# A change to a kernel

A Trainium2 kernel in Tile. Each change is traced through the code before it is run; then its result is given, and at the end why.

## The reference

~~~python
import jax
import jax.numpy as jnp
from jax import lax
import numpy as np
D_MODEL = 1024
BATCH = 1
SEQ = 2048
DEPTH = 1
N_MIXERS = 2
N_HEADS = 16
HEAD_DIM = D_MODEL // N_HEADS
KV_LATENT = D_MODEL // 4
IDX_HEADS = 8
IDX_DIM = 64
TOPK_MAX = 256
Q_BLOCK = 128
POOL_WINDOWS = (2, 4, 8, 16)
POOL_GROUPS = len(POOL_WINDOWS)
POOL_GROUP_DIM = D_MODEL // POOL_GROUPS
D_FF = -(-(8 * D_MODEL) // (3 * 256)) * 256
Q_COLS = N_HEADS * HEAD_DIM
QIDX_COLS = IDX_HEADS * IDX_DIM
A_IN_DIM = Q_COLS + KV_LATENT + QIDX_COLS + IDX_DIM + IDX_HEADS
N_A_LAYERS = (DEPTH + N_MIXERS - 1) // N_MIXERS
N_B_LAYERS = DEPTH // N_MIXERS
DEEPNORM_ALPHA = (2 * DEPTH) ** 0.25
DEEPNORM_BETA = (8 * DEPTH) ** -0.25
LN_EPS = 1e-5
RMS_EPS = 1e-6
kernel_name = 'hybrid_dsa_pool_deepnorm'
def alibi_slopes(n_heads):
    return jnp.exp2(-8.0 * jnp.arange(1, n_heads + 1, dtype=jnp.float32) / n_heads)
def layer_norm(x, g, b):
    xf = x.astype(jnp.float32)
    mu = jnp.mean(xf, axis=-1, keepdims=True)
    var = jnp.mean(jnp.square(xf - mu), axis=-1, keepdims=True)
    y = (xf - mu) * lax.rsqrt(var + LN_EPS)
    return (y * g.astype(jnp.float32) + b.astype(jnp.float32)).astype(x.dtype)
def rms_norm(x, g):
    xf = x.astype(jnp.float32)
    y = xf * lax.rsqrt(jnp.mean(jnp.square(xf), axis=-1, keepdims=True) + RMS_EPS)
    return (y * g.astype(jnp.float32)).astype(x.dtype)
def to_blocks(t, n_blocks):
    t = t.reshape((t.shape[0], n_blocks, Q_BLOCK) + t.shape[2:])
    return jnp.swapaxes(t, 0, 1)
def sparse_indexer_attention(h, w_in, w_uk, w_uv, kv_norm_g, w_o):
    bsz, seq, _ = h.shape
    topk = min(TOPK_MAX, seq // 4)
    n_blocks = seq // Q_BLOCK
    proj = h @ w_in
    offs = [Q_COLS, Q_COLS + KV_LATENT, Q_COLS + KV_LATENT + QIDX_COLS,
            Q_COLS + KV_LATENT + QIDX_COLS + IDX_DIM]
    q, c_kv, q_idx, k_idx, w_idx = jnp.split(proj, offs, axis=-1)
    q = q.reshape(bsz, seq, N_HEADS, HEAD_DIM)
    c_kv = rms_norm(c_kv, kv_norm_g)
    q_lat = jnp.einsum('blhd,hcd->blhc', q, w_uk) * (HEAD_DIM ** -0.5)
    q_idx = q_idx.reshape(bsz, seq, IDX_HEADS, IDX_DIM) * (IDX_DIM ** -0.5)
    w_idx = w_idx * (IDX_HEADS ** -0.5)
    slopes = alibi_slopes(N_HEADS)
    key_pos = jnp.arange(seq, dtype=jnp.int32)
    q_pos = key_pos.reshape(n_blocks, Q_BLOCK)
    def block(args):
        ql, qi, wi, qp = args
        rel = jax.nn.relu(jnp.einsum('bqhd,bsd->bqhs', qi, k_idx))
        score = jnp.einsum('bqh,bqhs->bqs', wi, rel).astype(jnp.float32)
        causal = key_pos[None, :] <= qp[:, None]
        score = jnp.where(causal[None], score, -jnp.inf)
        _, sel = lax.top_k(score, topk)
        valid = sel <= qp[None, :, None]
        c_sel = jax.vmap(lambda cb, ib: cb[ib])(c_kv, sel)
        logits = jnp.einsum('bqhc,bqkc->bhqk', ql, c_sel).astype(jnp.float32)
        dist = (qp[None, :, None] - sel).astype(jnp.float32)
        logits = logits - slopes[None, :, None, None] * dist[:, None]
        logits = jnp.where(valid[:, None], logits, -jnp.inf)
        p = jax.nn.softmax(logits, axis=-1).astype(c_sel.dtype)
        return jnp.einsum('bhqk,bqkc->bqhc', p, c_sel)
    o_lat = lax.map(block, (to_blocks(q_lat, n_blocks), to_blocks(q_idx, n_blocks),
                            to_blocks(w_idx, n_blocks), q_pos))
    o_lat = jnp.swapaxes(o_lat, 0, 1).reshape(bsz, seq, N_HEADS, KV_LATENT)
    o = jnp.einsum('blhc,hcd->blhd', o_lat, w_uv).reshape(bsz, seq, Q_COLS)
    return o @ w_o
def multiscale_pool_mixer(h, w_in, w_grp, scale, w_o):
    bsz, seq, _ = h.shape
    u = (h @ w_in).reshape(bsz, seq, POOL_GROUPS, POOL_GROUP_DIM)
    uf = u.astype(jnp.float32)
    cs = jnp.concatenate([jnp.zeros_like(uf[:, :1]), jnp.cumsum(uf, axis=1)], axis=1)
    end = jnp.arange(1, seq + 1, dtype=jnp.int32)[:, None]
    win = jnp.array(POOL_WINDOWS, dtype=jnp.int32)[None, :]
    start = jnp.maximum(end - win, 0)
    count = (end - start).astype(jnp.float32)
    g_idx = jnp.arange(POOL_GROUPS, dtype=jnp.int32)[None, :]
    mean = (cs[:, 1:] - cs[:, start, g_idx]) / count[None, :, :, None]
    pooled = (mean - uf).astype(h.dtype)
    y = jnp.einsum('blgc,gcd->blgd', pooled, w_grp).reshape(bsz, seq, D_MODEL) * scale
    return y @ w_o
def swiglu_ffn(h, w_gu, w_down):
    gate, up = jnp.split(h @ w_gu, 2, axis=-1)
    return (jax.nn.silu(gate) * up) @ w_down
def setup_inputs(seed: int = 0) -> dict:
    key = jax.random.key(seed)
    ks = jax.random.split(key, 17)
    nrm = jax.random.normal
    f32 = jnp.float32
    d = D_MODEL
    return {
        'x': nrm(ks[0], (BATCH, SEQ, d), f32),
        'a_w_in': nrm(ks[1], (N_A_LAYERS, d, A_IN_DIM), f32) * d ** -0.5,
        'a_w_uk': nrm(ks[2], (N_A_LAYERS, N_HEADS, KV_LATENT, HEAD_DIM), f32) * KV_LATENT ** -0.5,
        'a_w_uv': nrm(ks[3], (N_A_LAYERS, N_HEADS, KV_LATENT, HEAD_DIM), f32) * KV_LATENT ** -0.5,
        'a_kv_norm_g': 1.0 + 0.02 * nrm(ks[4], (N_A_LAYERS, KV_LATENT), f32),
        'a_w_o': nrm(ks[5], (N_A_LAYERS, Q_COLS, d), f32) * (Q_COLS ** -0.5) * DEEPNORM_BETA,
        'b_w_in': nrm(ks[6], (N_B_LAYERS, d, d), f32) * d ** -0.5,
        'b_w_grp': nrm(ks[7], (N_B_LAYERS, POOL_GROUPS, POOL_GROUP_DIM, POOL_GROUP_DIM), f32) * POOL_GROUP_DIM ** -0.5,
        'b_scale': 1.0 + 0.1 * nrm(ks[8], (N_B_LAYERS, d), f32),
        'b_w_o': nrm(ks[9], (N_B_LAYERS, d, d), f32) * (d ** -0.5) * DEEPNORM_BETA,
        'f_w_gu': nrm(ks[10], (DEPTH, d, 2 * D_FF), f32) * d ** -0.5,
        'f_w_down': nrm(ks[11], (DEPTH, D_FF, d), f32) * (D_FF ** -0.5) * DEEPNORM_BETA,
        'ln_mix_g': 1.0 + 0.02 * nrm(ks[12], (DEPTH, d), f32),
        'ln_mix_b': 0.02 * nrm(ks[13], (DEPTH, d), f32),
        'ln_ffn_g': 1.0 + 0.02 * nrm(ks[14], (DEPTH, d), f32),
        'ln_ffn_b': 0.02 * nrm(ks[15], (DEPTH, d), f32),
    }
def reference(x, a_w_in, a_w_uk, a_w_uv, a_kv_norm_g, a_w_o, b_w_in, b_w_grp, b_scale, b_w_o,
              f_w_gu, f_w_down, ln_mix_g, ln_mix_b, ln_ffn_g, ln_ffn_b):
    h = x
    for i in range(DEPTH):
        j = i // N_MIXERS
        if i % N_MIXERS == 0:
            mix = sparse_indexer_attention(h, a_w_in[j], a_w_uk[j], a_w_uv[j], a_kv_norm_g[j], a_w_o[j])
        else:
            mix = multiscale_pool_mixer(h, b_w_in[j], b_w_grp[j], b_scale[j], b_w_o[j])
        h = layer_norm(DEEPNORM_ALPHA * h + mix, ln_mix_g[i], ln_mix_b[i])
        h = layer_norm(DEEPNORM_ALPHA * h + swiglu_ffn(h, f_w_gu[i], f_w_down[i]), ln_ffn_g[i], ln_ffn_b[i])
    return h
_drawn_inputs = setup_inputs
def setup_inputs(seed=0):
    import zlib
    import numpy as np
    out = dict(_drawn_inputs(seed))
    spreads = {}
    factors = {'a_kv_norm_g': 8.0,
     'ln_mix_g': 2.771,
     'ln_ffn_g': 8.252,
     'ln_ffn_b': 8.229,
     'ln_mix_b': 6.164}
    for name, (base, spread) in spreads.items():
        noise = np.random.default_rng([zlib.crc32(name.encode()), seed]).standard_normal(out[name].shape)
        drawn = base * np.exp(spread * noise) if base else spread * noise
        out[name] = jnp.asarray(drawn.astype(out[name].dtype))
    for name, factor in factors.items():
        out[name] = (out[name] * factor).astype(out[name].dtype)
    return out
~~~

## The kernel

This version passes the check below. Parts that the changes do not touch are left out, as marked.

~~~python
# ... lines 1 to 6 stand in the diff
from concourse import mybir
from concourse.masks import make_identity
F32 = mybir.dt.float32
F32R = mybir.dt.float32r
F16 = mybir.dt.float16
BF16 = mybir.dt.bfloat16
I32 = mybir.dt.int32
U16 = mybir.dt.uint16
I16 = mybir.dt.int16
I8 = mybir.dt.int8
AF = mybir.ActivationFunctionType
ALU = mybir.AluOpType
AX = mybir.AxisListType
PSUM = bass.MemoryType.PSUM
DRAM = bass.MemoryType.DRAM
P = 128
D = 1024
T = 2048
KT = D // P
H = 16
HD = 64
NPAIR = H // 2
C = 256
IH = 8
TOPK = 256
DFF = 2816
NFF = DFF // P
NB = T // P
QUART = 512
NQUART = T // QUART
BPQ = QUART // P
ALPHA = 2.0 ** 0.25
NEG = -1.0e30
OFF_Q, OFF_C, OFF_QI, OFF_KI, OFF_WI = 0, 1024, 1280, 1792, 1856
WCOLS = 1056
XB = 8
NSM, NAQ, NPT = 14, 2, 4
PIECES, AHEAD = {1: 2, 2: 2}, {1: 2, 2: 1}
EARLY = 0, 5, 8
NEV, NRL, NRAW = 3, 2, 2
# ... lines 47 to 52 stand in the diff
    return [(0, n)] if n <= 512 else [(0, 512), (512, n - 512)]
def wide(n):
    if n == 640:
        c = 384
    elif n <= 1024:
        return [(0, n)]
    else:
        c = {1152: 768, 1280: 768, 1408: 896, 1536: 768, 1664: 768, 1792: 896}.get(n, 1024)
    return [(0, c), (c, n - c)]
def trunk(tc, x, w_in, w_uk, w_uv, kv_g, w_o, w_gu, w_down, lm_g, lm_b, lf_g, lf_b, out, stop=99):
    nc = tc.nc
    store = nc.scalar
    es = ExitStack()
    cst = es.enter_context(tc.tile_pool(name="cst", bufs=1))
    dram = es.enter_context(tc.tile_pool(name="dram", bufs=1, space=DRAM))
    class Banks:
        def __init__(self, name, **tags):
            self.tags = tags
            self.name = name
        def __enter__(self):
            self.cm = tc.tile_pool(name=self.name, bufs=1, space=PSUM, reuse_waits="tile")
            self.pool = self.cm.__enter__()
            return self
        def __exit__(self, *a):
            return self.cm.__exit__(*a)
        def __call__(self, tag):
            n, w = self.tags[tag]
            return self.pool.tile([P, 512 * w], F32, name=tag, tag=tag, bufs=n)
    ident = cst.tile([P, P], F32, name="ident")
    make_identity(nc, ident)
    phalf = cst.tile([P, BPQ], F32, name="phalf")
# ... lines 84 to 98 stand in the diff
    ks = dram.tile([NPAIR, 2, P, T], F32, name="ks")
    vs = dram.tile([T, D], F32, name="vs")
    os_ = dram.tile([NPAIR, P, T], F32, name="os_")
    rsd = dram.tile([NB, H, P], F32, name="rsd")
    hs = dram.tile([T, D], F32, name="hs")
    ht = [dram.tile([KT, P, QUART], F32, name=f"ht{q}") for q in range(NQUART)]
    gs = [dram.tile([NFF // 2, P, T // 2], F32, name=f"gs{i}") for i in range(7)]
    wkv = dram.tile([4, 2, P, D], F32, name="wkv")
    xs = dram.tile([NQUART, KT, 2, P, QUART], F32, name="xs")
    class Two:
        def __init__(self, first, second):
            self.first, self.second = first, second
        def tile(self, shape, dt, **k):
            return (self.first if k.get("tag") in ("wh", "wl", "wr", "hx01", "hx11", "s2", "s3") else self.second).tile(shape, dt, **k)
    def f(ap):
        return ap.bitcast(F32)
    def col(t, i):
        return t[:, i:i + 1]
    def split_lo(lo, src, hi, eng=None):
        (eng or nc.vector).tensor_tensor(out=lo, in0=src, in1=f(hi), op=ALU.subtract)
    def rsqrt_small(pool, var, eps, scale, tag, w=1, eng=nc.vector):
        v, y, t, z = (pool.tile([P, w], F32, name=tag + c, tag=tag + c, bufs=3) for c in "vytz")
        eng.tensor_scalar(out=v, in0=var, scalar1=scale, scalar2=eps, op0=ALU.mult, op1=ALU.add)
        nc.gpsimd.tensor_tensor(out=y, in0=v, in1=phalf[:, :w], op=ALU.pow)
        if w == 1:
            nc.vector.scalar_tensor_tensor(t, y, v, y, op0=ALU.mult, op1=ALU.mult)
        else:
            eng.tensor_tensor(out=t, in0=y, in1=y, op=ALU.mult)
            eng.tensor_tensor(out=t, in0=t, in1=v, op=ALU.mult)
        eng.tensor_scalar(out=t, in0=t, scalar1=-0.5, scalar2=1.5, op0=ALU.mult, op1=ALU.add)
        eng.tensor_tensor(out=z, in0=t, in1=y, op=ALU.mult)
        return z
    def wview(t, dims):
        n = int(np.prod(dims))
        pat = {2: "p (a b) -> p a b", 3: "p (a b c) -> p a b c"}[len(dims)]
        return t[:, :n].rearrange(pat, **dict(zip("abc", dims)))
    def load_split(pool, tag, dims, loads, nraw=NRAW, nhi=NHI, nlo=NLO, cols=WCOLS):
        raw = pool.tile([P, cols], F32, name=tag + "raw", tag=tag + "raw", bufs=nraw)
        hi = pool.tile([P, cols], F32R, name=tag + "hi", tag=tag + "hi", bufs=nhi)
        lo = pool.tile([P, cols], F32R, name=tag + "lo", tag=tag + "lo", bufs=nlo)
# ... lines 139 to 141 left out
        nc.gpsimd.tensor_scalar(out=hi[:, :n], in0=raw[:, :n], scalar1=1.0, scalar2=1.0, op0=ALU.mult, op1=ALU.mult)
        split_lo(lo[:, :n], raw[:, :n], hi[:, :n], nc.gpsimd)
        return wview(hi, dims), wview(lo, dims)
    def transposed(pool, bk, tag, src, t0, bufs, natbufs=2, nat=None, spill=None):
        his, los = [], []
        for kt in range(KT):
            if nat is not None:
                if kt % 4 == 0:
                    for a in range(BPQ):
                        nc.sync.dma_start(out=nat[a][:, kt * P:(kt + 4) * P], in_=src[t0 + a * P:t0 + (a + 1) * P, kt * P:(kt + 4) * P])
                xn = [nat[a][:, kt * P:(kt + 1) * P] for a in range(BPQ)]
            else:
                xt = pool.tile([P, BPQ, P], F32, name=tag + "n", tag=tag + "n", bufs=natbufs)
                nc.sync.dma_start(out=xt, in_=src[t0:t0 + QUART, kt * P:(kt + 1) * P].rearrange("(a p) c -> p a c", p=P))
                xn = [xt[:, a, :] for a in range(BPQ)]
            tp = bk("tp")
            for a in range(BPQ):
# ... lines 159 to 179 left out
    def mm3(o, terms):
        n = len(terms)
        for i, (lh, ll, rh, rl) in enumerate(terms):
# ... lines 183 to 197 left out
    def kv_weights():
        for i, w in enumerate((w_uk, w_uv)):
            u3 = w.rearrange("h (kt p) d -> p kt h d", p=P)
            for g in range(2):
                raw, hi, lo = S[7 + g][:, :D], S[9][:, :D].bitcast(F32R), S[10][:, :D].bitcast(F32R)
# ... lines 203 to 210 left out
        lo = pp.tile([P, WCOLS], F32R, name="wlo", tag="wlo", bufs=NLO)
# ... lines 212 to 214 left out
    def evac(pe, o, scale, dst, tok):
        hi, lo = (pe.tile([P, QUART], F32R, name=t, tag=t, bufs=NEV) for t in ("evh", "evl"))
        nc.scalar.activation(hi, o, AF.Copy, scale=scale)
        nc.vector.scalar_tensor_tensor(lo, o, scale, f(hi), op0=ALU.mult, op1=ALU.subtract)
# ... lines 219 to 226 left out
    def index_part(pp, pq, pe, bk, st, t):
        t0 = t * QUART
        tok = slice(t0, t0 + QUART)
        n0 = 8 if t == 1 else 12
        xx = transposed(pp, bk, "x", x, t0, XB, nat=[S[b] for b in range(n0, n0 + 4)], spill=xs[t] if t in (1, 2) else None)
        xh, xl = xx
        kst = st["kst"]
# ... lines 234 to 243 left out
        halves = [load_split(pp, "w", (4, C + IH), [
# ... lines 245 to 248 left out
        st["ct"] = cth, ctl
        cs = []
        ss = pq.tile([P, BPQ], F32, name="ss", tag="ss", bufs=2)
        for a in range(BPQ):
            sl = slice(a * P, (a + 1) * P)
            cb = bk("mm")
            mm3(cb[:, :C + IH], [(xh[k][:, sl], xl[k][:, sl], halves[k // 4][0][:, k % 4, :], halves[k // 4][1][:, k % 4, :]) for k in range(KT)])
# ... lines 256 to 258 left out
            nc.gpsimd.tensor_scalar(out=st["wi"][t * BPQ + a], in0=c[:, C:C + IH], scalar1=float(np.float32(IH ** -0.5)), scalar2=1.0, op0=ALU.mult, op1=ALU.mult)
            sq = pq.tile([P, C], F32, name="sq", tag="cn", bufs=2)
            nc.scalar.activation(sq, c[:, :C], AF.Square, accum_out=col(ss, a))
        rs = rsqrt_small(pq, ss, 1e-6, 1.0 / C, "rms", BPQ, nc.gpsimd)
        for a in range(BPQ):
            sl = slice(a * P, (a + 1) * P)
            cn = pq.tile([P, C], F32, name="cn", tag="cn", bufs=2)
            nc.vector.scalar_tensor_tensor(cn, cs[a][:, :C], col(rs, a), st["gb"], op0=ALU.mult, op1=ALU.mult)
# ... lines 267 to 269 left out
            tv = tp[:, :2 * P].rearrange("p (k q) -> p k q", k=2)
            nc.scalar.copy(cth[:, :, sl], tv)
            split_lo(ctl[:, :, sl], tv, cth[:, :, sl])
        return xx
    def scores(pq, bk, st, b):
        q0 = b * P
        wi = st["wi"][b]
        for h in range(IH):
# ... lines 278 to 283 left out
            for (w0, wn) in wide((b + 1) * P):
                o = bk("sc")
                for (s0, n) in chunks(wn):
                    for c in range(2):
                        nc.tensor.matmul(o[:, s0:s0 + n], lhsT=qd[:, c, h % 4, :], rhs=st["kst"][:, w0 + s0:w0 + s0 + n], start=(c == 0), stop=(c == 1))
                rl = pq.tile([P, 1024], F32, name="rl", tag="rl", bufs=NRL)
                nc.scalar.activation(rl[:, :wn], o[:, :wn], AF.Relu)
                sv = S[b][:, w0:w0 + wn]
                if h == 0:
                    nc.vector.tensor_scalar(out=sv, in0=rl[:, :wn], scalar1=wi[:, 0:1], scalar2=0.0, op0=ALU.mult, op1=ALU.add)
                else:
                    nc.vector.scalar_tensor_tensor(sv, rl[:, :wn], wi[:, h:h + 1], sv, op0=ALU.mult, op1=ALU.add)
        dg = S[b][:, q0:q0 + P]
        nc.gpsimd.affine_select(out=dg, in_=dg, pattern=[[-1, P]], compare_op=ALU.is_ge, fill=NEG, base=0, channel_multiplier=1)
    def heads_part(pp, pe, bk, t, xx):
        t0 = t * QUART
        tok = slice(t0, t0 + QUART)
        if xx is None:
            xx = reloaded(pp, "x", xs[t], XB)
        for j in range(NPAIR):
            o = proj_tile(pp, bk, xx, [(lambda v: v, w3[:, :, j * P:(j + 1) * P])])
            evac(pe, o, 0.125, qs[j], tok)
    def kv_part(pp, pe, bk, st, t):
        t0 = t * QUART
        tok = slice(t0, t0 + QUART)
        cth, ctl = st["ct"]
        for g in range(2):
            wh, wl = kv_load(pp, g)
            for jj in range(4):
                o = bk("mm")
                w2 = slice(2 * jj, 2 * jj + 2)
                mm3(o, [(wh[:, k, w2, :], wl[:, k, w2, :], cth[:, k, :], ctl[:, k, :]) for k in range(2)])
                evac(pe, o, 1.0, ks[4 * g + jj], tok)
        for g in range(2):
            wh, wl = kv_load(pp, 2 + g)
            for a in range(BPQ):
                sl = slice(a * P, (a + 1) * P)
                o = bk("mm")
                mm3(o, [(cth[:, k, sl], ctl[:, k, sl], wh[:, k, :, :], wl[:, k, :, :]) for k in range(2)])
                ve = pe.tile([P, 512], F32, name="ve", tag="evl", bufs=NEV)
                nc.scalar.copy(ve, o)
# ... lines 325 to 382 stand in the diff
            for i, b in enumerate(blocks):
                L = (b + 1) * P
                junk = tk.tile([P, T], I8, name="jv", tag="jv", bufs=1)
                nc.vector.tensor_scalar(out=junk[:, :L], in0=data(b), scalar1=col(tv, i), scalar2=lim - (L - TOPK),
                                        op0=ALU.is_lt, op1=ALU.add, accum_out=col(cnt, i))
# ... lines 388 to 407 stand in the diff
        sgn, neq, r = (small(tk, "s" + k) for k in ("sgn", "neq", "r"))
        s = tk.tile([P, T], I8, name="s", tag="v16", bufs=2)
        u = tk.tile([P, T], I8, name="u", tag="v16", bufs=2)
        nc.scalar.activation(s[:, :L], S[b], AF.Sign, bias=thr, scale=-1.0, accum_out=sgn)
        nc.scalar.activation(u[:, :L], s[:, :L], AF.Square, accum_out=neq)
        nc.vector.tensor_tensor(out=r, in0=neq, in1=sgn, op=ALU.subtract)
        nc.vector.tensor_scalar(out=r, in0=r, scalar1=0.5, scalar2=-float(TOPK), op0=ALU.mult, op1=ALU.add)
        ft = tk.tile([P, T], F32, name="ft", tag="big", bufs=2)
        nc.vector.tensor_tensor_scan(ft[:, :L], one.broadcast_to([P, L]), u[:, :L], r, op0=ALU.add, op1=ALU.subtract)
        nc.vector.scalar_tensor_tensor(ft[:, :L], s[:, :L], -4096.0, ft[:, :L], op0=ALU.mult, op1=ALU.subtract)
        o0 = T - P - b * P
        nc.vector.scalar_tensor_tensor(S[b], ft[:, :L], 1.0e30, kd[:, o0:o0 + L], op0=ALU.mult, op1=ALU.min)
    def attention(ak, ap, apb, bk, qlo, nk, bnd, early, between={}):
        nw = 2 if nk > bnd else 1
        sums_ = sums[b_ // BPQ] if (b_ := qlo // P) == 12 else ak.tile([P, (nk - qlo) // P, H], F32, name=f"sums{b_}")
        sums[b_ // BPQ] = sums_
        ng = (nk - qlo) // 256
        first, second = range(ng // 2), range(ng // 2, ng)
        tasks = [(j, first) for j in range(early)] + [(j, second) for j in range(early)] + [(j, range(ng)) for j in range(early, NPAIR)]
        work = [(i, j, g, g == groups[0], qlo + 256 * (groups[-1] + 1)) for i, (j, groups) in enumerate(tasks) for g in groups]
        keys, live, chained = {}, [0], []
        pcopy = nc.scalar.copy if nk < T else nc.any.tensor_copy
        def pe(ins):
            if chained:
                tc.keep_in_program_order(ins)
        def task(i, j, nkt):
            if i in between:
                between[i]()
            mark["pair"] = tc.cur_priority
            kk, vv = [], []
            for i, (k0, k1) in enumerate([(0, min(bnd, nkt)), (bnd, nkt)][:nw]):
                pool, n = (apb, "b") if i else (ak, "a")
                kk.append([])
                for e in range(2):
                    kt_ = pool.tile([P, 1024], F32R, name="kk" + n, tag="kk" + n, bufs=4)
# ... lines 443 to 445 left out
            for i, (k0, k1) in enumerate([(0, min(bnd, nkt)), (bnd, nkt)][:nw]):
# ... lines 447 to 451 left out
        class Group:
            def __init__(self, i, j, g, new, nkt):
                self.i, self.j, self.g, self.new, self.nkt = i, j, g, new, nkt
                self.q0 = qlo + g * 256
                self.b0 = self.q0 // P
                self.steps = (self.b0 + 2) // 2
# ... lines 458 to 460 left out
            def logits(self):
                j, g, b0, pr = self.j, self.g, self.b0, self.pr
# ... lines 463 to 467 left out
                for e in range(2):
                    slope = float(np.float32(2.0 ** (-8.0 * (2 * j + e + 1) / H)))
# ... lines 470 to 473 left out
                    for i in range(2):
                        L = (b0 + i + 1) * P
                        pr[e, i] = []
                        for wi_, (w0, wn) in enumerate([(0, min(L, bnd)), (bnd, L - bnd)][:nw]):
                            sm = ap.tile([P, 1024], F32, name="sm", tag="sm", bufs=NSM)
                            nc.gpsimd.tensor_scalar(out=sm[:, :wn], in0=S[b0 + i][:, w0:w0 + wn], scalar1=slope, scalar2=1.0, op0=ALU.mult, op1=ALU.mult)
# ... lines 480 to 486 left out
                            for (s0, n) in [(0, first), (first, wn - first)][:1 + (wn > first)]:
                                for c in range(2):
                                    pe(nc.tensor.matmul(o[:, s0:s0 + n], lhsT=qd[:, c, i * P:(i + 1) * P], rhs=kk[wi_][e][:, s0:s0 + n], start=(c == 0), stop=(c == 1)))
                            nc.vector.tensor_tensor_reduce(out=sm[:, :wn], in0=o, in1=sm[:, :wn], scale=-1.0, scalar=mx[:, i, 0:1] if wi_ else 3.0e38,
                                                           op0=ALU.add, op1=ALU.min, accum_out=mx[:, i, wi_:wi_ + 1])
                            if (i, wi_) == (1, nw - 1):
                                for i_ in range(2):
                                    for w_, (_, n, sm) in enumerate(pr[e, i_]):
                                        nc.scalar.activation(sm[:, :n], sm[:, :n], AF.Exp, bias=mx[:, i_, nw - 1:nw], scale=-1.0, accum_out=su[:, i_, e, w_:w_ + 1])
                                if nw == 2 and e == 1:
                                    nc.vector.tensor_reduce(out=total, in_=su, axis=AX.X, op=ALU.add)
                            self.ready = (e, i, wi_) == (1, 1, nw - 1)
# ... lines 499 to 504 left out
            def turned(self, s):
                out = []
                for kb in (2 * s, 2 * s + 1):
                    i0 = 1 if kb == self.b0 + 1 else 0
# ... lines 509 to 518 left out
            def values(self, turned):
                for kb, i0, n, pt in turned:
                    if kb == 0:
                        self.ob = bk("oc")
                    for e in range(2):
                        pe(nc.tensor.matmul(self.ob[e * HD:(e + 1) * HD, i0 * P:256], lhsT=self.vv[kb][:, e * HD:(e + 1) * HD],
                                            rhs=pt[:, e * n:(e + 1) * n], start=(kb == 0), stop=(kb == self.b0 + 1)))
                if kb == self.b0 + 1:
# ... lines 527 to 536 left out
        for n, grp in enumerate(todo):
            while not grp.ready:
                piece()
            for s in range(grp.steps):
                now = grp.turned(s)
                chained.append(1)
                for _ in range(PIECES[nw]):
# ... lines 544 to 546 left out
                behind = lambda grp=grp, now=now: grp.values(now)
        behind()
    def inverse_sums(pool, bk, b0, b1):
        n = (b1 - b0) * H
        rs = pool.tile([P, P], F32, name="u1", tag="u1", bufs=1)
        nc.vector.reciprocal(rs[:, :n], sums[b0 // BPQ].rearrange("p b h -> p (b h)"))
# ... lines 553 to 555 left out
        store.dma_start(out=rsd[b0:b1].rearrange("b h t -> (b h) t"), in_=rs[:n])
# ... lines 557 to 561 left out
    def layer_norm(pool, parts, gt, bt, tag, st=None, left=1, fast=False):
        w = D // 2
        if st is None:
            st = pool.tile([P, 2, 6], F32, name=tag + "st", tag=tag + "st", bufs=2)
            nc.vector.bn_stats(st[:, 0, :], parts[0])
        nc.vector.bn_stats(st[:, left, :], parts[left])
        mv = pool.tile([P, 2], F32, name=tag + "mv", tag=tag + "mv", bufs=2)
        nc.vector.bn_aggr(mv, st.rearrange("p a b -> p (a b)"))
        rs = rsqrt_small(pool, mv[:, 1:2], 1e-5, 1.0, tag)
        if fast:
            for i, r in enumerate(parts):
                nc.vector.scalar_tensor_tensor(r, r, mv[:, 0:1], gt[:, i * w:(i + 1) * w], op0=ALU.subtract, op1=ALU.mult)
            for i, r in enumerate(parts):
                nc.vector.scalar_tensor_tensor(r, r, rs, bt[:, i * w:(i + 1) * w], op0=ALU.mult, op1=ALU.add)
            return
        nmr = pool.tile([P, 1], F32, name=tag + "nm", tag=tag + "nm", bufs=2)
        nc.vector.scalar_tensor_tensor(nmr, mv[:, 0:1], -1.0, rs, op0=ALU.mult, op1=ALU.mult)
        for i, r in enumerate(parts):
            cs = slice(i * w, (i + 1) * w)
            nc.scalar.activation(r, r, AF.Identity, bias=nmr, scale=rs)
            nc.vector.tensor_tensor(out=r, in0=r, in1=gt[:, cs], op=ALU.mult)
            (nc.vector if i else nc.gpsimd).tensor_tensor(out=r, in0=r, in1=bt[:, cs], op=ALU.add)
# ... lines 584 to 589 left out
    def out_proj(fw, pools, bk):
# ... lines 591 to 611 left out
        def load(b):
            rows = slice(b * P, (b + 1) * P)
            parts = []
            for k in range(2):
# ... lines 616 to 625 left out
                nc.gpsimd.tensor_tensor(out=raw, in0=raw, in1=inv, op=ALU.mult)
# ... lines 627 to 630 left out
        def norm(b, os2):
            rows = slice(b * P, (b + 1) * P)
            r = [fe.tile([P, 512], F32, name="r", tag="cc", bufs=NCC) for n in range(2)]
            for n in range(2):
                cs = slice(n * 512, (n + 1) * 512)
                nc.sync.dma_start(out=r[n], in_=x[rows, cs])
                nc.vector.scalar_tensor_tensor(r[n], r[n], ALPHA, os2[n], op0=ALU.mult, op1=ALU.add)
# ... lines 638 to 641 left out
        def turn(b, r):
            for n in range(2):
# ... lines 644 to 648 left out
                store.dma_start(out=ht[b // BPQ][4 * n:4 * n + 4, :, b % BPQ * P:(b % BPQ + 1) * P].rearrange("k p t -> p k t"), in_=rt)
        gt = None
        for grp in [range(FIRST)] + [[b] for b in range(FIRST, NB)]:
# ... lines 652 to 663 left out
            else:
                in_ = [load(b) for b in grp]
            os2 = [[bk("mm") for n in range(2)] for b in grp]
            if len(grp) > 1:
                order = [(k, i, n) for k in range(KT) for i in range(FIRST) for n in range(2)]
            elif grp[0] == NB - 1:
# ... lines 670 to 679 left out
            if len(grp) > 1:
# ... lines 681 to 683 left out
            pending = [(b, norm(b, os2[i])) for i, b in enumerate(grp)]
# ... lines 685 to 687 left out
    def token_parts(fe, fp, half):
        parts = [[None] * 4 for _ in range(7)]
# ... lines 690 to 696 left out
        def sub(o, a, b):
            nc.vector.tensor_tensor(out=o, in0=a, in1=b, op=ALU.subtract)
        xs_ = {}
        def load(k, n, kt):
            v = fe.tile([P, QUART], F32, name="hx", tag=f"hx{k}{n}", bufs=2 if n else 4)
            nc.sync.dma_start(out=v, in_=ht[2 * half + n][4 * k + kt])
# ... lines 703 to 723 left out
    def weight_parts(fe, tag, src):
# ... lines 725 to 732 left out
        for i, v in enumerate((a11, a12, s2, s3, a22, s1, s4)):
            if i == 2:
                tt(s1, a21, a22, ALU.add)
                tt(s2, s1, a11, ALU.subtract)
            elif i == 3:
                tt(s3, a11, a21, ALU.subtract)
            elif i == 6:
                tt(s4, a12, s2, ALU.subtract)
# ... lines 741 to 745 left out
    def products(fe, fp, bk, wp_, hp, done, between):
# ... lines 747 to 752 left out
        def tt(o, a, b, op=ALU.add):
# ... lines 754 to 758 left out
        for _ in between:
# ... lines 760 to 762 left out
        done(1, 0, tt(tmp("cc", NCC), u3, prod(4), ALU.subtract))
# ... lines 764 to 769 left out
    def gate_up(fe, fp, bk, before):
        g3 = w_gu.rearrange("(kt p) c -> p kt c", p=P)
        for half in range(2):
            more = token_parts(fe, fp, half)
            hp = next(more)
            if half == 0:
                more = itertools.chain(more, before)
            for q in range(NFF // 2):
# ... lines 778 to 782 left out
                def up(m, n, c):
                    nc.vector.tensor_tensor(out=c, in0=c, in1=sil[m, n], op=ALU.mult)
                    g[m, n] = c
                def keep(i, c):
                    store.dma_start(out=gs[i][q, :, half * QUART:(half + 1) * QUART], in_=c)
                n = half * NFF + 2 * q
                products(fe, fp, bk, weight_parts(fe, "wr2" if n else "wr", g3[:, :, c0:c0 + 2 * P]), hp, gate, more)
                products(fe, fp, bk, weight_parts(fe, "wr", g3[:, :, DFF + c0:DFF + c0 + 2 * P]), hp, up, more)
                s1, s2, s4 = (fe.tile([P, QUART], F32, name="cc", tag="cc", bufs=NCC) for _ in range(3))
                for i, c in ((0, g[0, 0]), (1, g[1, 0]), (3, g[1, 1])):
                    keep(i, c)
                for i, o, a, b, op in ((4, s1, g[0, 1], g[1, 1], ALU.add), (6, g[0, 1], g[0, 0], g[0, 1], ALU.subtract),
                                       (5, s2, s1, g[0, 0], ALU.subtract), (2, s4, g[1, 0], s2, ALU.subtract)):
# ... lines 796 to 798 left out
    def down(fe, dp, bk):
        NK = NFF // 2
        NT = NB // 2
        gt, bt = ln_consts(dp, lf_g, lf_b, "lf")
        tag_u3 = ["s1", "s2", "s3", "u1", "u2", "u3"]
        t1, b22, st = {}, {}, {}
        def tile_(tag, bufs, dt=F32):
# ... lines 806 to 812 left out
        def weights(i, k):
# ... lines 814 to 817 left out
            if i == 5:
                b11, b12 = quadrant(tile_("hx01", 2), k, 0, 0), quadrant(tile_("hx11", 2), k, 0, 1)
                b22[k] = quadrant(dp.tile([P, 512], F32, name=f"b22{k}"), k, 1, 1)
                t1[k] = tt(dp.tile([P, 512], F32, name=f"t1{k}", tag=f"t1{k}"), b12, b11, ALU.subtract)
                return tt(b12, b22[k], t1[k], ALU.subtract)
            if i == 6:
                b12 = quadrant(tile_("hx01", 2), k, 0, 1)
                return tt(b12, b22[k], b12, ALU.subtract)
            if i == 4:
                return t1[k]
            if i == 3:
                b21, t2 = quadrant(tile_("hx01", 2), k, 1, 0), tt(tile_("hx11", 2), b22[k], t1[k], ALU.subtract)
                return tt(t2, t2, b21, ALU.subtract)
# ... lines 831 to 864 left out
        def rows(half, i):
            b = i + (i // BPQ + half) * BPQ
            return slice(b * P, (b + 1) * P)
        def residual(o, half, i, n):
            r = dp.tile([P, 512], F32, name="hr", tag="hr", bufs=2)
            nc.sync.dma_start(out=r, in_=hs[rows(half, i), n * 512:(n + 1) * 512])
            nc.vector.scalar_tensor_tensor(o, r, ALPHA, o, op0=ALU.mult, op1=ALU.add)
        def stats(half, i, y):
            st[half, i] = dp.tile([P, 2, 6], F32, name=f"st{half}{i}")
            nc.vector.bn_stats(st[half, i][:, half, :], y)
        def finish(half, i, y0, y1):
            layer_norm(dp, [y0, y1], gt, bt, "l2", st[half, i], 1 - half, half == 0 and i in FASTD)
            for n, y in enumerate((y0, y1)):
                store.dma_start(out=out[rows(half, i), n * 512:(n + 1) * 512], in_=y)
# ... lines 879 to 883 left out
        c11 = [tt(tile_("cc", NCC) if i < NCC else dp.tile([P, 512], F32, name=f"dc{i}"), p[i], u[i], ALU.add) for i in range(NT)]
# ... lines 885 to 888 left out
        for i in range(NT):
            tt(u[i], p[i], u[i], ALU.add)
        p = product(6)
        c21 = [tt(tile_(tag_u3[i], 1) if i < 6 else dp.tile([P, 512], F32, name=f"dv{i}"), p[i], u[i], ALU.add) for i in range(NT)]
# ... lines 893 to 896 left out
        for i in range(NT):
            nc.scalar.copy(c22[i], p[i])
            tt(u[i], p[i], u[i], ALU.add)
        for i in range(NT):
            tt(c22[i], c22[i], c21[i], ALU.add, nc.gpsimd)
# ... lines 902 to 906 left out
        for i in range(NT):
            tt(c21[i], c21[i], p[i], ALU.subtract)
# ... lines 909 to 912 left out
        for nb in LAST:
# ... lines 914 to 927 left out
            for c in range(nb):
                i = i0 + c
                tt(u[i], p[c], u[i], ALU.add)
# ... lines 931 to 937 left out
        for n in names:
            opened.pop(n).__exit__(None, None, None)
    opened = {}
    sbp = pool("sbp", "right")
    s1p = pool("s1p")
    tk = pool("tk")
    s0p = pool("s0p")
    S = {}
    for b in range(NB):
        S[b] = (s0p if b < 8 else s1p if b < 12 else sbp).tile([P, (b + 1) * P], F32, name=f"S{b}")
    kd = tk.tile([P, T], F16, name="kd")
    with later():
        kdi = S[NB - 5].bitcast(I32)
        for k in range(2):
            nc.gpsimd.iota(kdi[:, :T // 2], pattern=[[1, T // 2]], base=k * T // 2 - (T - P), channel_multiplier=-1)
            nc.vector.tensor_copy(kd[:, k * T // 2:(k + 1) * T // 2], kdi[:, :T // 2])
        for b in range(2):
            o0 = T - P - b * P
            L = (b + 1) * P
            nc.vector.tensor_copy(S[b], kd[:, o0:o0 + L])
            dg = S[b][:, b * P:L]
            nc.gpsimd.affine_select(out=dg, in_=dg, pattern=[[-1, P]], compare_op=ALU.is_ge, fill=NEG, base=0, channel_multiplier=1)
    with Banks("psb", big=(2, 2)) as big:
        pe = pool("pe")
        pp = pool("pp")
        pq = pool("pq", "right")
        with Banks("psp", tp=(2, 1), mm=(2, 1)) as sml:
            bk = lambda tag: big("big") if tag == "sc" else sml(tag)
            st = {"gb": pq.tile([P, C], F32, name="gb"), "kst": pq.tile([P, T], F32R, name="kst"),
                  "wi": [pq.tile([P, IH], F32, name=f"wi{b}") for b in range(NB)]}
            nc.sync.dma_start(out=st["gb"], in_=kv_g[0:1, :].broadcast_to([P, C]))
            done = {}
            for what, t in ((o[0], int(o[1])) for o in ORDER):
                if what == "i":
                    done[t] = index_part(pp, pq, pe, bk, st, t)
# ... lines 973 to 979 stand in the diff
                elif what == "w":
                    kv_weights()
                elif what == "k":
                    kv_part(pp, pe, bk, st, t)
                else:
                    heads_part(pp, pe, bk, t, done[t] if t in (0, 3) else None)
        close("pq", "pp")
        ak = pool("ak", "right")
        ap = pool("ap", "right")
        fw = None
        with Banks("psa", tp=(3, 1), oc=(1, 1)) as sml:
            bk = lambda tag: big("big") if tag == "mm" else sml(tag)
            if stop > 1:
                def rest():
                    with later():
                        topk_rest(tk, ((8, 4), (12, 4)))
                attention(ak, ap, None, bk, 0, 1024, 1024, EARLY[0], {REST: rest})
                inverse_sums(ak, bk, 0, 8)
            close("pe", "s0p")
            apb = pool("apb", "right")
            if stop > 2:
                attention(ak, ap, apb, bk, 1024, 1536, 768, EARLY[1])
                inverse_sums(ak, bk, 8, 12)
            close("tk", "s1p")
            fw = pool("fw")
            if stop > 3:
                attention(ak, ap, apb, bk, 1536, 2048, 1024, EARLY[2])
    if stop > 4:
        with Banks("psf", mm=(6, 1), tp=(2, 1)) as bk:
            pools = []
            wo_ = out_proj(fw, pools, bk)
            next(wo_)
            close("apb", "ap", "ak", "sbp")
            pools += [pool("fe"), pool("wp")]
            fe = Two(fw, pools[0])
# ... lines 1015 to 1028 left out
def program(stop=99):
    import concourse.bacc as bacc
    nc = bacc.Bacc("TRN2", target_bir_lowering=False, num_devices=1)
    shapes = dict(x=(T, D), a_w_in=(D, 1864), a_w_uk=(H, C, HD), a_w_uv=(H, C, HD), a_kv_norm_g=(1, C), a_w_o=(D, D),
                  f_w_gu=(D, 2 * DFF), f_w_down=(DFF, D), ln_mix_g=(1, D), ln_mix_b=(1, D), ln_ffn_g=(1, D), ln_ffn_b=(1, D))
    aps = [nc.dram_tensor("in_" + k, shapes[k], F32, kind="ExternalInput").ap() for k in _INS]
    out = nc.dram_tensor("out_0", (T, D), F32, kind="ExternalOutput").ap()
# ... lines 1036 to 1038 left out
def kernel(**inputs):
    from concourse.bass_utils import run_bass_kernel_spmd
# ... lines 1041 to 1043 left out
    return r.results[0]["out_0"].reshape(1, T, D)
~~~

## The check

Each version is built for the chip and then run in the instruction-level simulator with its race detector on. The run must end, and the outputs must be finite and agree with the reference within bounds. A version can fail by a data race, a semaphore race, a deadlock, NaN or inf, wrong values, a read of memory that it has not written, or a refusal by the build. The simulator fills memory that was never written with NaN and refuses most reads of bytes that still belong to an earlier tile. Tile gives a tile its slot at its first write; tiles of one tag take their slots in the order in which the code first writes them, while other ready work may be reordered; a deadlock over slots is found when the kernel is built. The race detector takes semaphore waits and drains, with what follows from them, as order. Queue order serves between TensorE's matmuls and transposes, except in the row-tile case below; on another engine it does not order a compute instruction's write after an earlier compute instruction's read, whatever the distance. It also counts as data races, when nothing orders them, two engines on one PSUM bank and 32-partition quadrant, reads included; two matmuls from different row tiles of one tiling mode into one bank and quadrant; and two Pool instructions in which different Q7 cores both read or both write the same 16 partitions, the cores being counted from each operand's start partition. A wait on an engine's compute instruction covers its earlier compute instructions. Most reads of SBUF or PSUM bytes last written under another tensor's name are refused, padding included.

## Change 1, to the kernel above

~~~diff
--- before.py
+++ after.py
@@ -1,6 +1,7 @@
 import itertools
 import math
 from contextlib import ExitStack
+from statistics import NormalDist
 import numpy as np
 import concourse.bass as bass
 import concourse.tile as tile
@@ -47,6 +48,7 @@
 NHI, NLO = 2, 2
 NCS = 4
 ORDER = "i0 w0 k0 h0 i1 k1 i2 f0 k2 i3 k3 h3 h2 h1".split()
+ROUNDS = 9
 BITS = {0: ([2], [3]), 1: ([4, 5], [6, 7]), 2: ([8, 9], [10, 11]), 3: ([12, 13], [14, 15])}
 def chunks(n):
     assert n <= 1024 and n != 640
@@ -84,15 +86,25 @@
     nc.vector.memset(phalf, -0.5)
     one = cst.tile([P, 1], F32, name="one")
     nc.vector.memset(one, 1.0)
-    mid, top = (cst.tile([P, 1], F32, name=n) for n in ("mid", "top"))
-    nc.gpsimd.memset(mid, 1.5 - 2.0 ** -17)
-    nc.gpsimd.memset(top, 1.75 - 2.0 ** -17)
+    half = cst.tile([P, BPQ], F32, name="half")
+    nc.gpsimd.memset(half, 0.5)
     it8 = cst.tile([P, 8], F32, name="it8")
     for i in range(8):
-        nc.gpsimd.memset(it8[:, i:i + 1], float(i + 1))
+        nc.gpsimd.memset(it8[:, i:i + 1], float(TOPK - 1 - i))
     lima = cst.tile([P, NB], F32, name="lima")
     for b in range(NB):
         nc.gpsimd.memset(lima[:, b:b + 1], float(2 * TOPK - 1 - (b + 1) * P))
+    rowi = cst.tile([P, 1], I32, name="rowi")
+    rowf = cst.tile([P, 1], F32, name="rowf")
+    zrow = cst.tile([P, NB], F32, name="zrow")
+    nc.gpsimd.iota(rowi, pattern=[[0, 1]], base=0, channel_multiplier=1)
+    nc.gpsimd.tensor_copy(rowf, rowi)
+    for b in range(2, NB):
+        z0, z1 = (NormalDist().inv_cdf(1.0 - (TOPK - 0.5) / n) for n in (b * P + (21 if b == 2 else 1), (b + 1) * P))
+        nc.gpsimd.tensor_scalar(out=zrow[:, b:b + 1], in0=rowf, scalar1=(z1 - z0) / (P - 1), scalar2=z0, op0=ALU.mult, op1=ALU.add)
+    steps = cst.tile([P, ROUNDS + 1], F32, name="steps")
+    for i in range(ROUNDS + 1):
+        nc.gpsimd.memset(steps[:, i:i + 1], -2.0 * 0.3 / 2 ** i)
     sums = {3: cst.tile([P, 4, H], F32, name="sums3")}
     qis = dram.tile([2, IH * HD, T], F32, name="qis")
     qs = dram.tile([NPAIR, 2, P, T], F32, name="qs")
@@ -325,58 +337,57 @@
                 store.dma_start(out=vs[t0 + a * P:t0 + (a + 1) * P, g * 512:(g + 1) * 512], in_=ve)
     def small(tk, tag, dt=F32, m=1, bufs=2):
         return tk.tile([P, m], dt, name=tag, tag=tag, bufs=bufs)
-    rank = cst.tile([P, NB], F32, name="rank")
+    above = cst.tile([P, NB], F32, name="above")
     thr = cst.tile([P, NB], F32, name="thr")
-    def topk_bits(tk, grp, act):
-        n = len(grp)
-        every = grp + act
-        cnt, g, tv = (small(tk, k, F32, n) for k in ("cnt", "g", "t"))
-        t = {b: col(tv, i) for i, b in enumerate(grp)}
-        for b in act:
-            t[b] = small(tk, "ta", F32, 1, 4)
-        last = (grp[-1] + 1) * P
-        lim = float(last - 2 * TOPK)
-        def halves(b):
-            v = S[b].bitcast(I16).rearrange("p (l two) -> p l two", two=2)
-            return v[:, :, 1], S[b].bitcast(U16).rearrange("p (l two) -> p l two", two=2)[:, :, 0]
-        for b in every:
-            L = (b + 1) * P
-            m = tk.tile([P, T], I32, name="m", tag="big", bufs=2)
-            si = S[b].bitcast(I32)
-            nc.vector.tensor_scalar(out=m[:, :L], in0=si, scalar1=31, scalar2=0x7fffffff, op0=ALU.arith_shift_right, op1=ALU.bitwise_and)
-            nc.vector.tensor_tensor(out=si, in0=si, in1=m[:, :L], op=ALU.bitwise_xor)
-        search(tk, grp, lim, cnt, g, tv, lambda b: halves(b)[0], -0.5, 16384.0)
-        for b in act:
-            nc.gpsimd.memset(t[b], -0.5)
-        step = 16384.0
-        for _ in range(16):
+    def topk_near(tk, grp, act):
+        every = sorted(grp + act)
+        b0, n = every[0], len(every)
+        mv, sg, t0 = tk.tile([P, n, 2], F32, name="mv", tag="mv", bufs=2), small(tk, "sg", F32, n), small(tk, "t0", F32, n)
+        for i, b in enumerate(every):
+            s6 = small(tk, "s6", F32, 6)
+            nc.vector.bn_stats(s6, S[b][:, :min(512, b * P)])
+            nc.vector.bn_aggr(mv[:, i, :], s6)
+        nc.gpsimd.tensor_tensor(out=sg, in0=mv[:, :, 1], in1=half[:, :n], op=ALU.pow)
+        nc.gpsimd.tensor_tensor(out=t0, in0=zrow[:, b0:b0 + n], in1=sg, op=ALU.mult)
+        nc.gpsimd.tensor_tensor(out=t0, in0=t0, in1=mv[:, :, 0], op=ALU.add)
+        st, t = {}, {b: col(t0, i) for i, b in enumerate(every)}
+        for i, b in enumerate(every):
+            st[b] = small(tk, "st", F32, ROUNDS + 1, 4)
+            nc.gpsimd.tensor_scalar(out=st[b], in0=steps, scalar1=col(sg, i), scalar2=3.0 if b == 2 else 1.0, op0=ALU.mult, op1=ALU.mult)
+        m = len(grp)
+        lim = float((grp[-1] + 1) * P - TOPK)
+        cnt, g = small(tk, "cnt", F32, m), small(tk, "g", F32, m)
+        for r in range(ROUNDS):
+            for i, b in enumerate(grp):
+                L = (b + 1) * P
+                junk = tk.tile([P, T], I8, name="jv", tag="jv", bufs=1)
+                nc.vector.tensor_scalar(out=junk[:, :L], in0=S[b], scalar1=t[b], scalar2=lim - (L - TOPK),
+                                        op0=ALU.is_lt, op1=ALU.add, accum_out=col(cnt, i))
+            nc.vector.tensor_scalar(out=g, in0=cnt, scalar1=lim + 0.5, scalar2=0.5 if r < ROUNDS - 1 else 1.0, op0=ALU.is_gt, op1=ALU.subtract)
+            for i, b in enumerate(grp):
+                nc.vector.scalar_tensor_tensor(t[b], col(g, i), col(st[b], r), t[b], op0=ALU.mult, op1=ALU.add)
             for b in act:
                 L = (b + 1) * P
                 junk = tk.tile([P, T], I8, name="ja", tag="ja", bufs=1)
                 ca, ga = small(tk, "ca", F32, 1, 4), small(tk, "ga", F32, 1, 4)
-                nc.scalar.activation(junk[:, :L], halves(b)[0], AF.Sign, bias=t[b], scale=-1.0, accum_out=ca)
+                nc.scalar.activation(junk[:, :L], S[b], AF.Sign, bias=t[b], scale=-1.0, accum_out=ca)
                 nc.scalar.activation(ga, ca, AF.Sign, bias=lima[:, b:b + 1], scale=1.0)
-                nc.scalar.activation(t[b], ga, AF.Identity, bias=t[b], scale=-step)
-            step /= 2
-        m8 = {}
+                nc.scalar.activation(t[b], ga, AF.Identity, bias=t[b], scale=col(st[b], r + 1))
         for b in every:
             L = (b + 1) * P
-            lo = tk.tile([P, T], F32, name="lo", tag="big", bufs=2)
-            nc.gpsimd.tensor_scalar(out=lo[:, :L], in0=halves(b)[1], scalar1=2.0 ** -16, scalar2=1.0, op0=ALU.mult, op1=ALU.add)
-            nc.vector.scalar_tensor_tensor(S[b], halves(b)[0], t[b], lo[:, :L], op0=ALU.subtract, op1=ALU.add)
+            far = tk.tile([P, T], F32, name="far", tag="big", bufs=2)
             junk = tk.tile([P, T], I8, name="ja", tag="ja", bufs=1)
-            half, below, above, up = (small(tk, k, F32, 1, 4) for k in ("half", "below", "above", "up"))
-            nc.scalar.activation(junk[:, :L], S[b], AF.Sign, bias=mid, scale=-1.0, accum_out=below)
-            nc.scalar.activation(half, below, AF.Sign, bias=lima[:, b:b + 1], scale=1.0)
-            nc.scalar.activation(up, half, AF.Identity, bias=top, scale=-0.25)
-            junk = tk.tile([P, T], I8, name="ja", tag="ja", bufs=1)
-            nc.scalar.activation(junk[:, :L], S[b], AF.Sign, bias=up, scale=-1.0, accum_out=above)
-            nc.vector.scalar_tensor_tensor(lo[:, :L], S[b], up, S[b], op0=ALU.is_lt, op1=ALU.mult)
-            m8[b] = small(tk, "m8", F32, 8, 4)
-            nc.vector.max(out=m8[b], in_=lo[:, :L])
-            nc.vector.tensor_scalar(out=col(rank, b), in0=above, scalar1=0.5, scalar2=TOPK - 0.5 * L, op0=ALU.mult, op1=ALU.add)
-            hit = small(tk, "hit", F32, 8, 2)
-            nc.vector.scalar_tensor_tensor(hit, it8, col(rank, b), m8[b], op0=ALU.is_equal, op1=ALU.mult, accum_out=col(thr, b))
+            minus = small(tk, "minus", F32, 1, 2)
+            if b in act:
+                nc.scalar.activation(minus, t[b], AF.Identity, bias=col(st[b], ROUNDS), scale=-1.0)
+            else:
+                nc.scalar.activation(minus, t[b], AF.Copy, scale=-1.0)
+            nc.scalar.activation(far[:, :L], S[b], AF.Relu, bias=minus, scale=1.0)
+            nc.scalar.activation(junk[:, :L], far[:, :L], AF.Sign, accum_out=col(above, b))
+            nc.vector.scalar_tensor_tensor(far[:, :L], far[:, :L], -3.0e38, S[b], op0=ALU.mult, op1=ALU.add)
+            m8, hit = small(tk, "m8", F32, 8, 2), small(tk, "hit", F32, 8, 2)
+            nc.vector.max(out=m8, in_=far[:, :L])
+            nc.vector.scalar_tensor_tensor(hit, it8, col(above, b), m8, op0=ALU.is_equal, op1=ALU.mult, accum_out=col(thr, b))
     def search(tk, blocks, lim, cnt, g, tv, data, start, step):
         nc.vector.memset(tv, start)
         for _ in range(16):
@@ -388,20 +399,46 @@
             nc.vector.tensor_scalar(out=g, in0=cnt, scalar1=lim, scalar2=0.5, op0=ALU.is_gt, op1=ALU.subtract)
             nc.vector.scalar_tensor_tensor(tv, g, -2.0 * step, tv, op0=ALU.mult, op1=ALU.add)
             step /= 2
+    def topk_bits(tk, b0, n):
+        cnt, g, tv = (small(tk, k, F32, BPQ) for k in ("cnt2", "g2", "tv"))
+        cnt, g, tv = cnt[:, :n], g[:, :n], tv[:, :n]
+        lim = float((b0 + n) * P - 2 * TOPK)
+        blocks = range(b0, b0 + n)
+        def halves(b):
+            v = S[b].bitcast(I16).rearrange("p (l two) -> p l two", two=2)
+            return v[:, :, 1], S[b].bitcast(U16).rearrange("p (l two) -> p l two", two=2)[:, :, 0]
+        for b in blocks:
+            L = (b + 1) * P
+            m = tk.tile([P, T], I32, name="m", tag="big", bufs=2)
+            si = S[b].bitcast(I32)
+            nc.vector.tensor_scalar(out=m[:, :L], in0=si, scalar1=31, scalar2=0x7fffffff, op0=ALU.arith_shift_right, op1=ALU.bitwise_and)
+            nc.vector.tensor_tensor(out=si, in0=si, in1=m[:, :L], op=ALU.bitwise_xor)
+        search(tk, blocks, lim, cnt, g, tv, lambda b: halves(b)[0], -0.5, 16384.0)
+        for i, b in enumerate(blocks):
+            L = (b + 1) * P
+            lo = tk.tile([P, T], F32, name="lo", tag="big", bufs=2)
+            nc.vector.tensor_scalar(out=lo[:, :L], in0=halves(b)[1], scalar1=2.0 ** -16, scalar2=1.0, op0=ALU.mult, op1=ALU.add)
+            nc.vector.scalar_tensor_tensor(S[b], halves(b)[0], col(tv, i), lo[:, :L], op0=ALU.subtract, op1=ALU.add)
+        search(tk, blocks, lim, cnt, g, thr[:, b0:b0 + n], lambda b: S[b], 1.5 - 2.0 ** -17, 0.25)
     def topk_rest(tk, groups):
-        worst = small(tk, "worst", F32, 1)
-        nc.vector.tensor_reduce(out=worst, in_=rank[:, groups[0][0]:groups[-1][0] + groups[-1][1]], axis=AX.X, op=ALU.max)
+        b0, b1 = groups[0][0], groups[-1][0] + groups[-1][1]
+        ge, ok = small(tk, "ge", F32, 8, 1)[:, :b1 - b0], small(tk, "ok", F32, 8, 1)[:, :b1 - b0]
+        nc.vector.tensor_scalar(out=ge, in0=above[:, b0:b1], scalar1=float(TOPK - 8), scalar2=1.0, op0=ALU.is_ge, op1=ALU.mult)
+        nc.vector.scalar_tensor_tensor(ok, above[:, b0:b1], float(TOPK - 1), ge, op0=ALU.is_le, op1=ALU.mult)
+        least = small(tk, "least", F32, 1)
+        nc.vector.tensor_reduce(out=least, in_=ok, axis=AX.X, op=ALU.min)
         row = tk.tile([P, T], I8, name="jr", tag="ja", bufs=1)[0:1].bitcast(F32)[:, :P]
-        nc.sync.dma_start(out=row, in_=worst)
+        nc.sync.dma_start(out=row, in_=least)
+        all_ = tk.tile([1, 1], F32, name="all", tag="all", bufs=1)
         wi_ = tk.tile([1, 1], I32, name="worsti", tag="worsti", bufs=1)
-        nc.vector.tensor_reduce(out=wi_, in_=row, axis=AX.X, op=ALU.max)
+        nc.vector.tensor_reduce(out=all_, in_=row, axis=AX.X, op=ALU.min)
+        nc.vector.tensor_scalar(out=wi_, in0=all_, scalar1=-8.0, scalar2=9.0, op0=ALU.mult, op1=ALU.add)
         w = nc.vector.value_load(wi_, min_val=1, max_val=TOPK)
         with tc.If(w > 8):
-            cnt, g = small(tk, "cnt2", F32, NB), small(tk, "g2", F32, NB)
-            for b0, n in groups:
-                search(tk, range(b0, b0 + n), float((b0 + n) * P - 2 * TOPK), cnt[:, :n], g[:, :n], thr[:, b0:b0 + n], lambda b: S[b], 1.5 - 2.0 ** -17, 0.25)
-        for b0, n in groups:
-            for b in range(b0, b0 + n):
+            for g0, n in groups:
+                topk_bits(tk, g0, n)
+        for g0, n in groups:
+            for b in range(g0, g0 + n):
                 select(tk, b, col(thr, b))
     def select(tk, b, thr):
         L = (b + 1) * P
@@ -973,7 +1010,7 @@
                     for b in range(max(2, t * BPQ), (t + 1) * BPQ):
                         scores(pq, bk, st, b)
                     with later():
-                        topk_bits(tk, *BITS[t])
+                        topk_near(tk, *BITS[t])
                 elif what == "f":
                     with later():
                         topk_rest(tk, ((2, 2), (4, 4)))
~~~

### Trace

1. The diff, hunk by hunk.
 - Import: `NormalDist`, host arithmetic only.
 - `ROUNDS = 9`.
 - Constants: `mid`, `top` go. `half`, `rowi`, `rowf`, `zrow`, `steps` come, and `it8` now holds 255 down to 248.
 - `rank` becomes `above`. `topk_bits(grp, act)` gives way to `topk_near`, with tags mv, sg, t0, s6, st, minus, cnt, g, jv, ja, ca, ga, big, m8, hit.
 - A new `topk_bits(tk, b0, n)` runs inside the `If`, with tags cnt2, g2, tv, big.
 - `topk_rest` tests `ge`, `ok`, `least`, `all_`, `wi_`.
 - The call site names `topk_near`.
 No PSUM, matmul or explicit semaphore is altered.

2. Constants. For b=2, `inv_cdf` receives 1-255.5/277 = 0.078 and 1-255.5/384 = 0.335. For b=15 it receives 1-255.5/1921 = 0.867 and 1-255.5/2048 = 0.875. All lie inside (0,1). `rowi` is filled by iota before `tensor_copy(rowf, rowi)`. `zrow` columns 2 to 15 are written, and reads start at `zrow[:, b0:b0+n]` with b0 at least 2. `steps` has 10 columns, all written. Every reader has its writer.

3. Statistics. `bn_stats(s6, S[b][:, :min(512, b * P)])` reads 256 columns for b=2, 384 for b=3 and 512 from b=4 on, all before the causal diagonal, so no NEG enters. `bn_aggr` fills both columns of `mv[:, i, :]`. The `pow` reads `half[:, :n]` with n = 2 or 4, and `half` has BPQ = 4 columns. Variance is positive on random scores. The Pool operands are all in SBUF. Closed.

4. VectorE search, by hand, for grp [8, 9]. `lim` = 1280-256 = 1024. For b=8, L=1152, the seed is 1024-896 = 128, so cnt = less + 128. The test cnt > 1024.5 means less is at least 897 = L-TOPK+1, hence at most 255 at or above t. Then g=0.5 and t moves by 0.5*(-0.6) sg = -0.3 sg. Round 7 moves 0.3/128. Round 8 subtracts 1.0: g is 0 or -1, so t stays or rises by 0.6/256 sg, exactly the remaining error of 0.3/128. t ends on the side with at most 255 above if the start was within range. The old accumulator form has the same seed in the comparison: less+lim-(L-TOPK) against lim. The int8 `junk` value is not read, and `search` already seeds 128 for b=4 in group (4,4).

5. ScalarE search. ca = L-2*gt without ties, `lima` = 511-L, so `ga` = +1 exactly when gt is at most 255. The column `r + 1` holds -0.3/2^r, from column 1 at r=0 to column 9 at r=8, within 10 columns. Final `minus` = -t-0.6/512 sg, which raises t by 0.3/256 sg, the leftover error. The two engines agree.

6. Does the exact threshold come out? `above` counts Sign(Relu(S-t)). Elements not above keep far=0, and 0*-3e38+S returns S exactly. With above=255 the wanted value is the first of `m8`, and `it8[0]` = 255. With above=248 it is the eighth, and `it8[7]` = 248. The product by `is_equal` and the sum keep that value exactly, also when another entry is NEG. `select` compares S itself, which `topk_near` never writes. Correct in the raw domain.

7. Overflow. far times -3.0e38 exceeds fp32 range once far is above about 1.13. Scores have row deviation near 0.6, so the largest entries can pass that, and -inf stands in `far`. Does it spread? `nc.vector.max` picks the eight largest. L-above is at least about 100 in block 2 near the target count, so none of the eight is -inf, and no 0*-inf forms. Should a row miss so badly that fewer than eight remain, `thr` can turn NaN but `ok` is 0 and the fallback rewrites it. The infinity stays in a scratch tile. The stated condition is on finite outputs, so this is a residual risk if the simulator objects to intermediates.

8. Fallback decision. `ok` is 1 for 248 to 255, else 0. `ge` and `ok` tiles have 8 columns and b1-b0 is 6 or 8. `least` goes by DMA into a row of 128 floats in tag ja, fully written before the min. `wi_` = 9-8*all_, which is 1 or 9, within 1..256. `w > 8` runs the exact search when any row missed, for instance row 0 of block 2, where the guess z=-1.42 may be far from -2.5 although the tripled steps reach about 1.8 sg.

9. Inside the `If`, `w` comes from `nc.vector.value_load`. Which engines appear there? Both mask operations, `search`, `lo` and the final subtraction are `nc.vector`; the Pool form of `lo` was replaced by VectorE. The xor mask is computed once per block, since `topk_near` leaves S raw. The high-half search starts at -0.5 with step 16384, the second at 1.5-2^-17 into `thr[:, b0:b0+n]`. Each group of S and thr changes together, and the selects over all groups follow. Both paths give a consistent pair.

10. Slots. The `st` tag has 4 buffers and at most 4 live blocks. `t0`, `sg` and `mv` have one tile per call and 2 buffers. `s6` dies within its trip. Apart from `row`, `ja` and `jv` with one buffer hold only dead scratch. `big` has 2 buffers and each `far` dies at `max`, before another pair is required. `m` and `lo` are never live together with more than one other. Within each call `least`, `ge` and `ok` end before the next. No cycle. Growth is at most 160 bytes per partition.

11. Same-engine hazards. In-place updates of `t[b]` on ScalarE and VectorE touch separate columns of `t0`. Pool writes `st` and `t0` before either reader, and Tile places semaphores on these accesses, also on S between ScalarE reads and the VectorE xor. The removed block held no manual waits.

12. Forecast. The riskiest new access is the `max` over `far` with its possible -inf entries. It is closed for the result by the hundred or more unmarked entries per row and by `ok`, though an intermediate-finiteness check would catch it. No race, slot cycle or wrong index was found. A pass is the likelier result.

Verdict before the run: it passes the check (chance of passing: 70 in 100).

### Result

The version produced NaN or inf.

~~~text
NonfiniteError: far_894 has 5706 nonfinite elements, 11.60888671875%
~~~

## Trying a fix

Step 7 found this overflow. The message's `far_894` is block 2's tile: 5706 is 11.609 percent of 128 x 384 elements. The repair must keep marked entries far below every candidate yet finite, so the factor -3.0e38 is what has to shrink.

~~~diff
--- before.py
+++ after.py
@@ -385,5 +385,5 @@
             nc.scalar.activation(far[:, :L], S[b], AF.Relu, bias=minus, scale=1.0)
             nc.scalar.activation(junk[:, :L], far[:, :L], AF.Sign, accum_out=col(above, b))
-            nc.vector.scalar_tensor_tensor(far[:, :L], far[:, :L], -3.0e38, S[b], op0=ALU.mult, op1=ALU.add)
+            nc.vector.scalar_tensor_tensor(far[:, :L], far[:, :L], -1.0e30, S[b], op0=ALU.mult, op1=ALU.add)
             m8, hit = small(tk, "m8", F32, 8, 2), small(tk, "hit", F32, 8, 2)
             nc.vector.max(out=m8, in_=far[:, :L])
~~~

With -1.0e30 the product stays finite until far passes about 3.4e8, while a gap of 1e-9 still gives -1e21, below any causal score. Unmarked entries keep S exactly. Marked entries may rank above NEG, but an accepted row with 248 to 255 above has enough unmarked causal scores, since each row has at least 257. No slot or order changes. The remaining risk is a fault in the fallback or selection that the stop hid. Chance of passing: 85 in 100.

The patched version passed the check.

The run confirms that no NaN or inf is left under the check and that values, slots and races pass; the patched version was not run on a chip. The one changed factor cures the fault: the overflow is gone, not hidden, and no order is added. It gives up nothing of the change. The run does not show whether the fallback in the `If` was taken.

## Why change 1 failed

The rule that decides is the check's: NaN or inf can fail a version even in an intermediate tile, as the message shows. The old code masked without a large factor: `op0=ALU.is_lt, op1=ALU.mult` multiplied each bounded score by 0 or 1, so nothing could overflow.

By the code, a chip would likely be unharmed: with 248 to 255 marked, at least 129 finite entries remain for `max`, and a row outside that range sends both groups to `topk_bits`. This was not run on a chip.

The trace in hindsight. Step 7 is where the forecast went wrong. It worked out the overflow correctly ("once far is above about 1.13") and then set it aside: "The stated condition is on finite outputs, so this is a residual risk". The check also lists NaN or inf as a failure of its own, beside wrong values, and the result shows that this covers a scratch tile. Step 12 repeated the mistake by closing the access "for the result", although it named the intermediate check.

Step 7 also used a figure that the printed code does not derive, "row deviation near 0.6", and drew no count from it. `zrow` would have given more: for row 0 of b=2 the guess is z = -1.42, so even average keys lie 1.42 deviations above the initial threshold, and the top keys much further. With the deviation that step 7 assumed, an overflow was therefore to be expected on ordinary data. The reasoning that `max` never selects -inf near the target count holds, but it answers whether the values are right, not whether every written element is finite.

To carry over. When a large constant is multiplied in to mask values, divide the fp32 limit by it and compare the quotient with the operand's plausible range. Under this check an infinity in a scratch tile that a later instruction such as `max` reads fails even if that instruction does not select it.
